# A change to a kernel

A Trainium2 kernel in raw Bass. Each change is traced through the code before it is run; then its result is given, and at the end why.

## The inputs

From the reference program:

~~~python
D_MODEL = 1024
BATCH = 1
SEQ = 256
DEPTH = 2
GRID_W = 64
CTX_LEN = 256
EPS = 1e-6
F32 = jnp.float32
MLA_HEADS = 4
MLA_Q_RANK = 256
MLA_KV_RANK = 128
MLA_NOPE = 64
MLA_ROPE = 32
MLA_V = 64
MLA_QK = MLA_NOPE + MLA_ROPE
Q_BLOCK = 128
ROPE_BASE = 10000.0
HG_HEADS = 4
HG_DK = 64
HG_DV = 64
ML_HEADS = 4
ML_DK = 64
ML_DV = 64
RT_HEADS = 4
RT_DK = 64
RT_DV = 64
CHUNK = 64
N_BRANCH = 4
BRANCH_W = 256
D_FF = 4 * D_MODEL
IN_SIZES = (
    MLA_Q_RANK, MLA_KV_RANK, MLA_ROPE,
    HG_HEADS * HG_DK, HG_HEADS * HG_DV, HG_HEADS * HG_DK, HG_HEADS * HG_DK, HG_HEADS * HG_DV,
    ML_HEADS * ML_DK, ML_HEADS * ML_DK, ML_HEADS * ML_DV, ML_HEADS * ML_DV, 4 * ML_HEADS,
    RT_HEADS * RT_DK, RT_HEADS * RT_DK, RT_HEADS * RT_DV, RT_HEADS * RT_DV,
    N_BRANCH * D_MODEL,
)
IN_WIDTH = sum(IN_SIZES)
kernel_name = 'hybrid_mla_hgrn2_mlstm_retention_dit'
~~~

The reference program's inputs, by name, type and shape:

~~~text
x: float32 [1, 256, 1024]
c: float32 [1, 1024]
ctx: float32 [1, 256, 1024]
c_ctx: float32 [1024]
w_mod: float32 [2, 1024, 6144]
b_mod: float32 [2, 6144]
norm1_g: float32 [2, 1024]
norm2_g: float32 [2, 1024]
w_in: float32 [2, 1024, 7856]
mla_qa_g: float32 [2, 256]
mla_kva_g: float32 [2, 128]
w_uq: float32 [2, 256, 384]
w_ukv: float32 [2, 128, 512]
mla_qn_g: float32 [2, 96]
mla_kn_g: float32 [2, 96]
hg_lb_raw: float32 [2, 256]
hg_norm_g: float32 [2, 64]
ml_gate_b: float32 [2, 16]
ml_norm_g: float32 [2, 64]
rt_decay_logit: float32 [2, 2, 4]
rt_norm_g: float32 [2, 64]
w_branch: float32 [2, 4, 256, 1024]
w_out: float32 [2, 1024, 1024]
w_ff1: float32 [2, 1024, 4096]
w_ff2: float32 [2, 4096, 1024]
~~~

## The kernel

This version passes the check below. Parts that the changes do not touch are left out, as marked.

~~~python
from contextlib import ExitStack
import concourse.bass as bass
from concourse import mybir
ALU = mybir.AluOpType
ACT = mybir.ActivationFunctionType
F32 = mybir.dt.float32
F32R = mybir.dt.float32r
BF16 = mybir.dt.bfloat16
U16 = mybir.dt.uint16
AX_X = mybir.AxisListType.X
P = 128
D = 1024
# ... lines 13 to 16 left out
HEADS = 4
# ... lines 18 to 26 left out
IN_COLS = {
    "ql": (0, 256), "kv": (256, 416),
    "hq": (416, 672), "hv": (672, 928), "hff": (928, 1184), "hfb": (1184, 1440), "hg": (1440, 1696),
# ... lines 30 to 34 left out
FILL = {
# ... lines 36 to 43 left out
    def up(self, event):
        self.count += 1
        self.events[event] = self.count
        return self.sem, 1
    def at(self, event):
        return self.sem, self.reached.get(event, 1)
# ... lines 50 to 72 left out
FIRST = 4
FIRST_TILES = [(name, j) for name in ("hff", "hfb") for j in range(2)]
# ... lines 75 to 78 left out
PARTED = [("in", n) for n in ("hff", "hfb", "hv", "hg", "mq", "mk", "mv", "mo", "rq", "rk", "rv", "rg")]
# ... lines 80 to 97 left out
def ff_block(l, f):
    half, i = divmod(f, 2 * KD)
    return ("ff1", l, KD * half + i) if i < KD else ("ff2", l, i - KD, half)
def ff_product(l, f, j=1):
    kind, _, b, *half = ff_block(l, f)
    return ("f1", l, 2 * b + j) if kind == "ff1" else ("f2", l, b, half[0])
def gate_blocks(l, n, js=range(4)):
    return [key for j in js for key in [("gate", l, n, j)] + extra(l, "gate", (n, j))]
def weight_plan():
    plan = []
    for l in range(DEPTH):
        for n in ("hff", "hfb", "hq", "hv", "hg", "mq", "mk", "mv", "mo", "rq", "rk", "rv", "rg"):
# ... lines 110 to 134 left out
TB = {"mf": (0, 512), "mb": (512, 1024), "pair": (1024, 1024 + 6 * 128)}
NTB = 1792
NTR = 4 * 512 + 512
def build(nc, io, reached):
    with ExitStack() as ctx:
# ... lines 140 to 148 left out
        pair_mask = tb[:, TB["pair"][0]:TB["pair"][1]].bitcast(U16)
# ... lines 150 to 225 left out
        EARLY = unit(4, 4).rearrange("p (h t) -> p h t", h=HEADS)
# ... lines 227 to 229 left out
        PT = [unit(20, n).rearrange("p (h c t) -> p h c t", h=HEADS, c=n) for n in (4, 2)]
# ... lines 231 to 233 left out
        for n, L in enumerate([1, 2, 4, 8, 16, 32, 64, 128]):
# ... lines 235 to 263 left out
        RPTS = [[unit(i) for i in units] for units in ((17, 18, 19), (20, 21, 22), (36, 37, 38), (23, 24, 39))]
# ... lines 265 to 273 left out
        product = signal("product")
# ... lines 275 to 296 left out
        s_hd = signal("hgrn_decayed")
        s_hm = signal("hgrn_masked")
        s_hp = signal("hgrn_probs")
# ... lines 300 to 367 left out
        FW, BW = slice(0, 64), slice(64, P)
# ... lines 369 to 381 left out
        def _(pe):
            turn = [0]
            holder = {}
            def bank(name, fixed=None):
                b = ROTATING + fixed if fixed is not None else turn[0] % ROTATING
                turn[0] += fixed is None
                before = holder.get(b)
                if before is not None and frees:
                    sig, event = frees[before]
                    pe.wait_ge(*signals[sig].at(event))
                holder[b] = name
                new_banks[name] = b
                return PS[b]
# ... lines 395 to 493 left out
            def first_products(l):
# ... lines 495 to 497 left out
                for k in range(KD):
                    pair = k // 2 + 1 if l == 0 and k % 2 == 0 and k // 2 + 1 < FIRST else None
                    if pair:
                        first_rows(pair)
# ... lines 502 to 508 left out
                    if pair:
                        first_columns(pair)
# ... lines 511 to 534 left out
            def spread(key, columns, nt, m=P):
                ps = bank(key)
                for s in range(nt):
                    last = pe.matmul(ps[0:m, s * P:(s + 1) * P], columns[:, s:s + 1].broadcast_to([P, m]),
                                     tab("ident"), start=True, stop=True)
                last.then_inc(*product.up(key))
            def merge(l, n, ms=range(KD)):
                nt = T if l == 0 else LAT
                last_round = 1 if l == 0 else 0
                for m in ms:
                    j, i = divmod(m, 2)
# ... lines 546 to 556 left out
            def branch_turn(n, l, g):
                pe.wait_ge(*s_ov.at(("on", n, l, g)))
                ps = bank(("ot", n, l, g))
                for j in range(2):
                    for i in range(2):
                        last = pe.transpose(ps[:, (2 * j + i) * P:(2 * j + i + 1) * P],
                                            RS[:, g, (2 * i + j) * P:(2 * i + j + 1) * P], tab("ident"))
                last.then_inc(*product.up(("ot", n, l, g)))
            def scores(o, d, h, s, n, queries, start=True, stop=True):
                keys = (EARLY[FW], LATE[BW])[d]
                return pe.matmul(o, keys[:, h, s:s + n], queries, start=start, stop=stop)
            def query(d, h, t, n):
                return (LATE[FW], EARLY[BW])[d][:, h, t:t + n]
            def hgrn_self(l):
                pe.wait_ge(*s_pa.at(("hq", l, 1)))
                if l:
                    pe.wait_ge(*s_hd.at(("kf", l)))
                chunks = [(c, bank(("hl", l, 0, c))) for c in range(4 if l == 0 else 2)]
                for h in range(HEADS):
                    for n in range(2):
                        for c, ps in chunks:
                            d = (c + n + h) % 2
                            if n:
                                pe.wait_ge(*product.at(("self", l, h, c)))
                            last = scores(ps[:, h * P:(h + 1) * P], d, h, c * P, P, query(d, h, c * P, P), n == 0, n == 1)
                            if n == 0:
# ... lines 583 to 589 stand in the diff
                pe.wait_ge(*s_hd.at(("early", l, L)))
                for j in range(HEADS // group):
                    pair = [bank(("hl", l, L, d, j)) for d in range(2)]
                    for i in range(8):
                        h, c = divmod(group * nch * j + i, nch)
                        for x in range(2 if L < 64 else 1):
                            for d, ps in enumerate(pair):
                                y = 64 * (x ^ d)
# ... lines 598 to 604 stand in the diff
                                last = scores(o, d, h, a, 64, q)
                                if i == 7 and (x or L == 64):
                                    last.then_inc(*product.up(("hl", l, L, d, j)))
            def hgrn_cross(l):
                nseg = 2 if l == 0 else 1
                pe.wait_ge(*s_hd.at(("late", l, 128)))
                pe.wait_ge(*s_hd.at(("early", l, 128)))
                for j in range(2):
                    pair = [bank(("h128", l, j, d)) for d in range(2)]
                    for i in range(2):
                        for g in range(nseg):
                            o = (i * nseg + g) * P
                            for d, ps in enumerate(pair):
                                h = 2 * j + i
# ... lines 619 to 624 stand in the diff
                for s in range(2):
                    for n in range(2):
                        for h, ps in enumerate(outs):
                            d = (h + n + s) % 2
                            if n:
                                pe.wait_ge(*product.at(("far", l, s, h)))
                            last = scores(ps[:, s * 256:(s + 1) * 256], d, h, LAT + s * P, P, query(d, h, 0, LAT), n == 0, n == 1)
                            if n == 0:
                                last.then_inc(*product.up(("far", l, s, h)))
                            elif s:
                                last.then_inc(*product.up(("h256", l, h)))
            def hgrn_values(l):
                new_last[("in", l, "rv")] = ("rv", l, 3)
                nt = T if l == 0 else LAT
                rounds = nt // LAT
                done = 0
                for j in range(2):
                    ps = bank(("o", HG, l, j), fixed=j)
                    for i in range(2 * rounds):
                        for step in range(16 // (2 * rounds)):
                            t, k = divmod(done, KD)
                            if k == 0:
                                pv = bank(("rv", l, t))
                            value_step(l, "rv", t, k, pv)
                            done += 1
                        if i + j == 0:
                            pe.wait_ge(*s_hx.at(("x256", l, 3)))
                            pe.wait_ge(*s_hp.at(("pt", l, 32, 1, 1 - l)))
                        other = i + 1 - 2 * (i % 2)
                        blocks = [(PT[l][:, :, i, :], i), (XP1[:, :, other * P:(other + 1) * P], other)]
# ... lines 655 to 658 left out
            def weigh_pair(o, j, blocks, values):
                for n, (scores, s) in enumerate(blocks):
                    for e in range(2):
                        h = 2 * j + e
                        last = pe.matmul(o[64 * e:64 * e + 64], values[:, s, h * HD:(h + 1) * HD], scores[:, h],
# ... lines 664 to 688 left out
            def mlstm_scores(l, h):
# ... lines 690 to 693 left out
                pair = [bank(("lqk", l, h, b)) for b in range(2)]
                for i in range(2):
                    s = slice(i * P, (i + 1) * P)
                    for ps, k, q in ((pair[0], LK[near, j, s], LQ[near, j, 0:LAT]), (pair[1], LK2[far, j, s], LQ2[far, j, :])):
                        last = pe.matmul(ps[:, i * 256:(i + 1) * 256], k, q, start=True, stop=True)
                        if i:
                            last.then_inc(*product.up(("lqk", l, h, 0 if ps is pair[0] else 1)))
# ... lines 701 to 707 left out
            def mlstm(l):
# ... lines 709 to 715 left out
                for h in range(HEADS):
                    for d in range(2):
                        ps = bank(("lM", l, h, d))
                        one = tab("ident")[32 * d:32 * d + 4, 32 * d + h:32 * d + h + 1].broadcast_to([4, P])
# ... lines 720 to 747 left out
            def retention_scores(l, j):
                for b in range(3 if l == 0 else 2):
                    pair = [bank(("rqk", l, 2 * j + e, b)) for e in range(2)]
                    q0 = LAT if b == 2 else 0
                    for i in range(2):
                        s = i if b == 0 else 2 + i
                        for e, ps in enumerate(pair):
# ... lines 755 to 759 left out
            def retention_values(l, j):
                pe.wait_ge(*s_rv.at(("prob", l, 2 * j + 1, 2 if l == 0 else 1)))
                ps = bank(("o", RT, l, j), fixed=j)
                for g in range(2 if l == 0 else 1):
                    o = ps[:, g * LAT:(g + 1) * LAT]
                    keys = range(4) if g == 0 else (4, 5)
                    for b in keys:
                        for e in range(2):
                            h = 2 * j + e
                            pt = RPTS[h][b // 2][:, 256 * (b % 2):256 * (b % 2) + 256]
                            last = pe.matmul(o[64 * e:64 * e + 64], RV[:, b - 2 * g, h * HD:(h + 1) * HD], pt,
# ... lines 771 to 853 left out
            def mla_output(l, j, g, n):
                pe.wait_ge(*s_aa.at(("pt", l, 2 * j + 1, g, 1)))
# ... lines 856 to 864 left out
            def mla_spread(l):
                pe.wait_ge(*s_av.at(("asum", l)))
                for j in range(2):
                    ps = bank(("rb", l, j))
                    for t in range(4 if l == 0 else 2):
                        g, i = divmod(t, 2)
                        for e in range(2):
                            c = 4 * i + 2 * j + e
                            last = pe.matmul(ps[64 * e:64 * e + 64, t * P:(t + 1) * P],
                                             asum[:, g, c:c + 1].broadcast_to([P, HD]), tab("ident"), start=True, stop=True)
                    last.then_inc(*product.up(("rb", l, j)))
            def ff_multiply(l, f):
                nt = T if l == 0 else LAT
                kind, _, b, *half = ff_block(l, f)
# ... lines 879 to 881 left out
                for j in range(width // P):
# ... lines 883 to 885 left out
                    for k in range(kt):
                        if j == 0 and k % (kt // 2) == 0:
                            pe.wait_ge(*s_wlo.at((l, f, k // (kt // 2))))
                        if f % (2 * KD) == KD:
                            pe.wait_ge(*s_f2.at(("hid", l, 16 * half[0] + k)))
# ... lines 891 to 894 left out
            def ff_first(l):
                nt = T if l == 0 else LAT
                tiles = [(f, j, bank(ff_product(l, f, j))) for f in range(2) for j in range(2)]
                for k in range(KD):
# ... lines 899 to 902 left out
                            pe.wait_ge(*s_wlo.at((l, f, k // 4)))
                        pe.matmul(ps[:, 0:nt], w_hi, H_HI[:, k, 0:nt], start=(k == 0), stop=False)
                        pe.matmul(ps[:, 0:nt], w_lo, H_HI[:, k, 0:nt], start=False, stop=False)
                    pe.wait_ge(*s_hl.at(("hl", l, k)))
                    for f, j, ps in tiles:
                        w_hi = ff_parts(l, f)[0].rearrange("p (k c) -> p k c", k=KD)[:, k, j * P:(j + 1) * P]
                        last = pe.matmul(ps[:, 0:nt], w_hi, H_LO[:, k, 0:nt], start=False, stop=(k == KD - 1))
                        if k == KD - 1:
                            last.then_inc(*product.up(ff_product(l, f, j)))
            pe.wait_ge(s_const.sem, 16 * CONSTS)
            for l in range(DEPTH):
                nt = T if l == 0 else LAT
                rounds = range(2 if l == 0 else 1)
                if l == 0:
                    first_rows(0)
                norm_sum(l, 0)
                first_products(l)
                def fill(tiles):
                    for name, j in tiles:
                        proj(l, name, j)
                fill([("hq", 0), ("hq", 1)])
                fill([("hv", j) for j in range(4)])
                hgrn_self(l)
                fill(FILL[0])
                for L in LEVELS:
                    hgrn_level(l, L)
# ... lines 929 to 934 stand in the diff
                fill([("rk", 0), ("rk", 1)])
                mlstm_rows(l)
                hgrn_values(l)
                mlstm_turn(l)
                for j in range(2):
                    proj(l, "rg", j)
                    if j == 0:
                        for i in range(2):
                            branch_sum(HG, l, i)
                merge(l, HG, [0, 1])
                mlstm(l)
                for j in range(2):
                    proj(l, "kv", j)
                for j in range(2):
                    proj(l, "ql", j)
                for g in rounds:
                    branch_turn(ML, l, g)
                merge(l, ML, [0])
                retention_turn(l)
                mla_heads(l)
                retention(l)
                work = work_of(l)
                mla_scores(l, *work[0])
                for j in range(2):
                    branch_sum(RT, l, j)
                for n, (h, g) in enumerate(work):
# ... lines 961 to 982 left out
        def _(sp):
# ... lines 984 to 1016 left out
            for b, pair in ((8, 1), (9, 2), (10, 2), (11, 3)):
                sp.wait_ge(*product.at(("mrow", pair)))
                load_home(b)
            for n in range(3, len(plan)):
                load(n)
                if plan[n][0] == "gate" and plan[n][2:] == (HG, 1):
# ... lines 1023 to 1026 left out
                    sp.wait_ge(*s_hd.at(("early", l, 256)))
# ... lines 1028 to 1049 left out
        def _(act):
# ... lines 1051 to 1066 left out
            def norm(l, w):
# ... lines 1068 to 1070 left out
                if w == 0 and l:
                    part_high(l, ("in", "hff"))
# ... lines 1073 to 1092 left out
                if l == 0 and w == 0:
                    part_high(l, ("in", "hff"))
# ... lines 1095 to 1142 left out
            def hgrn_halves(l):
                act.wait_ge(*s_hp.at(("pt", l, 32, 1, 1 - l)))
                for j in range(2 if l == 0 else 1):
                    for d, (rows, t) in enumerate(((FW, BW), (BW, FW))):
                        ps = read(act, ("hl", l, 64, d, j))
                        freed(("hl", l, 64, d, j), "hgrn_cross", ("x64", l, d, j))
                        o = PT[l][rows].rearrange("p h c t -> p (h c) t")[:, 8 * j:8 * j + 8, t]
# ... lines 1150 to 1184 left out
            def evac(l, name, j):
                nt = T if l == 0 else LAT
                key = (name, l, j)
                if name in ("hff", "hfb"):
                    ps = read(act, key)
                    keys, r = (EARLY, FW) if name == "hff" else (LATE, BW)
                    for i in range(2):
                        src = ps[64 * i:64 * i + 64, :]
                        act.activation(keys[r, 2 * j + i, :], src, ACT.Sigmoid, scale=-1.0)
                        last = act.activation(FT[r, 2 * j + i, :], src, ACT.Sigmoid)
                elif name == "hq":
                    ps = read(act, key)
                    for i in range(2):
                        for queries, r in ((LATE, FW), (EARLY, BW)):
                            last = act.activation(queries[r, 2 * j + i, 0:nt], ps[64 * i:64 * i + 64, 0:nt], ACT.Silu)
                elif name == "hg":
                    ps = read(act, key)
                    last = act.activation(HGT[:, j, 0:nt], ps[:, 0:nt], ACT.Silu)
                elif name == "mq":
                    ps = read(act, key)
                    last = act.activation(LQ[:, j, 0:nt], ps[:, 0:nt], ACT.Copy)
                elif name == "mk":
                    ps = read(act, key)
                    last = act.activation(LK[:, j, :], ps[:, :], ACT.Copy, scale=HD ** -0.5)
                elif name == "mo":
                    ps = read(act, key)
                    last = act.activation(LO[:, j, 0:nt], ps[:, 0:nt], ACT.Sigmoid)
                elif name == "rg":
                    ps = read(act, key)
                    last = act.activation(RG[:, j, 0:nt], ps[:, 0:nt], ACT.Silu)
                else:
                    return
                freed(key, "projected_scalar", key)
                last.then_inc(*s_pa.up(key))
            def hgrn_cross(l):
                n = T if l == 0 else LAT
                for j in range(2):
                    for d in range(2):
                        ps = read(act, ("h128", l, j, d))
                        freed(("h128", l, j, d), "hgrn_cross", ("x128", l, j, d))
# ... lines 1225 to 1230 stand in the diff
                    freed(("h256", l, h), "hgrn_cross", ("x256", l, h))
                    act.activation(XP2[:, h, :], ps[:, :], ACT.Copy).then_inc(*s_hx.up(("x256", l, h)))
            def branch_features(n, l):
                nt = T if l == 0 else LAT
                for j in range(2):
                    ps = read(act, ("o", n, l, j))
                    act.activation(SQ[:, j, 0:nt], ps[:, 0:nt], ACT.Square, scale=HD ** -0.5)\
                        .then_inc(*s_oa.up(("osq", n, l, j)))
                if n == HG:
                    part_high(l, ("gate", HG, 0))
                act.preload_act_table_set("natural_log_exp_and_others")
                for j in range(2):
                    ps = read(act, ("os", n, l, j))
                    freed(("os", n, l, j), "branch_raw", ("oln", n, l, j))
                    act.activation(RS[:, j, 0:nt], ps[:, 0:nt], ACT.Ln, bias=tab("eps")).then_inc(*s_oa.up(("oln", n, l, j)))
                for j in range(2):
                    act.wait_ge(*s_oa.at(("oln", n, l, j)))
                    act.activation(RS[:, j, 0:nt], RS[:, j, 0:nt], ACT.Exp, scale=-0.5).then_inc(*s_oa.up(("ort", n, l, j)))
            def branch_tokens(l):
                rounds = range(2 if l == 0 else 1)
                act.wait_ge(*s_lp.at(("add", l, HEADS - 1)))
                for g in rounds:
                    src = LOT[:, 2 * g:2 * g + 2, :, :].rearrange("p s h f -> p (s h f)")
                    act.activation(SQ[:, g, :], src, ACT.Square).then_inc(*s_oa.up(("osq", ML, l, g)))
                retention_decay(l, 0)
# ... lines 1256 to 1397 left out
            def mla_turned(l, h, g, n):
                s0 = 0 if g == 0 else 2
                for i in range(2):
                    ps = read(act, ("at", l, h, g, i))
                    freed(("at", l, h, g, i), "mla_scalar", ("pt", l, h, g, i))
# ... lines 1403 to 1405 left out
                    act.activation(APT[n % 4][:, s0:4, i * P:(i + 1) * P],
                                   ps[:, :].rearrange("p (s t) -> p s t", s=4)[:, s0:4, :], ACT.Copy)\
                        .then_inc(*s_aa.up(("pt", l, h, g, i)))
# ... lines 1409 to 1413 left out
            retention_decays()
            for l in range(DEPTH):
                nt = T if l == 0 else LAT
                norm(l, 0)
                if l == 0:
                    condition_row_gates()
                part_high(l, ("in", "hq"))
                for name in ("hff", "hfb", "hq"):
                    for j in range(2):
                        evac(l, name, j)
                    if name == "hfb":
                        act.preload_act_table(ACT.Silu)
                    if name == "hff":
                        part_high(l, ("in", "hv"))
                part_high(l, ("in", "hg"))
                part_high(l, ("in", "mq"))
                for j in range(2):
                    evac(l, "hg", j)
                part_high(l, ("in", "mk"))
                for j in range(2):
                    evac(l, "mq", j)
                part_high(l, ("in", "mv"))
                for j in range(2):
                    evac(l, "mk", j)
                part_high(l, ("in", "mo"))
                gate_high(l)
# ... lines 1440 to 1447 stand in the diff
                part_high(l, ("in", "rv"))
                part_high(l, ("in", "rg"))
                branch_features(HG, l)
                for j in range(2):
                    evac(l, "rg", j)
                swap_halves(l)
                merge(l, HG, [0, 1])
                mlstm(l)
                part_high(l, ("in", "ql"))
                branch_tokens(l)
                mla_keys(l)
                part_high(l, ("gate", ML, 0))
                mla_latents(l)
                mla_head_norms(l)
                merge(l, ML, ML_FILL)
                branch_features(RT, l)
                work = work_of(l)
                mla_exp(l, *work[0], 0)
                for n, (h, g) in enumerate(work):
                    if n + 1 < len(work):
                        mla_exp(l, *work[n + 1], n + 1)
                    mla_turned(l, h, g, n)
                    merge(l, RT, rt_fill(l, n))
                for j in range(2):
                    ps = read(act, ("rb", l, j))
                    freed(("rb", l, j), "branch_raw", ("rb", l, j))
# ... lines 1474 to 1494 left out
        def _(dve):
            def norm(l, w):
# ... lines 1497 to 1506 left out
                for k in range(KD):
# ... lines 1508 to 1518 left out
                    if l == 0 and w == 0 and k == 1:
                        part_low(l, ("in", "hff"))
# ... lines 1521 to 1524 left out
            def input_low(l, w, k):
# ... lines 1526 to 1535 left out
                last.then_inc(*s_hl.up((("ml", "hl")[w], l, k)))
# ... lines 1537 to 1580 left out
            def first_modulation(i):
# ... lines 1582 to 1585 left out
                dve.tensor_tensor(m, ps[:, 0:8].rearrange("p (j x s) -> p j x s", j=2, x=2),
                                  b.unsqueeze(3).broadcast_to([P, 2, 2, 2]), ALU.add).then_inc(*s_mod.up(("first", i)))
                dve.wait_ge(*s_mod.at(("first", i)))
                k = slice(2 * i, 2 * i + 2)
                dve.scalar_tensor_tensor(out=coefv[:, 0, 0, k], in0=modv[:, 0, 8 + 2 * i:10 + 2 * i, :], scalar=1.0,
                                         in1=prm(0, "g1")[:, k].unsqueeze(2).broadcast_to([P, 2, 2]),
                                         op0=ALU.add, op1=ALU.mult).then_inc(*s_mod.up(("coef", 0, 0, i)))
                dve.wait_ge(*s_mod.at(("coef", 0, 0, i)))
            def mixer_dot(b):
# ... lines 1595 to 1597 left out
                if b == 12:
                    dve.wait_ge(*s_hd.at(("late", 0, 256)))
                    dve.wait_ge(*s_hd.at(("early", 0, 256)))
# ... lines 1601 to 1639 left out
            def dot_sums(l, b, n):
# ... lines 1641 to 1643 left out
                dve.tensor_tensor(modv[:, l, m, 0:sides], modv[:, l, m, 0:sides],
                                  prm(l, "bmod")[:, m].unsqueeze(2).broadcast_to([P, 2 * n, sides]), ALU.add)\
                    .then_inc(*s_mod.up(("sum", l, b)))
                dve.wait_ge(*s_mod.at(("sum", l, b)))
                for w, scale in ((0, 4), (1, 16)):
                    if l and b <= scale < b + n:
                        dve.scalar_tensor_tensor(out=coefv[:, l, w, :, 0:sides],
                                                 in0=modv[:, l, 24 * w + 8:24 * w + 16, 0:sides], scalar=1.0,
                                                 in1=prm(l, ("g1", "g2")[w]).unsqueeze(2).broadcast_to([P, KD, sides]),
                                                 op0=ALU.add, op1=ALU.mult).then_inc(*s_mod.up(("coef", l, w)))
                        dve.wait_ge(*s_mod.at(("coef", l, w)))
            def modulation(pack):
# ... lines 1656 to 1659 left out
                dve.tensor_tensor(modv[:, l, m, :].rearrange("p (x j) s -> p j x s", j=2),
                                  ps[:, 0:4 * n].rearrange("p (j x s) -> p j x s", j=2, x=n),
                                  prm(l, "bmod")[:, m].rearrange("p (x j) -> p j x", j=2).unsqueeze(3).broadcast_to([P, 2, n, 2]),
                                  ALU.add).then_inc(*s_mod.up(pack))
                for w, scale in ((0, 4), (1, 16)):
                    if (l or w) and b <= scale < b + n:
                        dve.wait_ge(*s_mod.at(pack))
                        if pack[1] + n < scale + 4:
                            continue
                        dve.scalar_tensor_tensor(out=coefv[:, l, w], in0=modv[:, l, 24 * w + 8:24 * w + 16, :], scalar=1.0,
                                                 in1=prm(l, ("g1", "g2")[w]).unsqueeze(2).broadcast_to([P, KD, 2]),
                                                 op0=ALU.add, op1=ALU.mult).then_inc(*s_mod.up(("coef", l, w)))
                        dve.wait_ge(*s_mod.at(("coef", l, w)))
            def evac(l, name, j):
                nt = T if l == 0 else LAT
                key = (name, l, j)
                if name in ("hv", "rv"):
                    ps = read(dve, key)
                    last = dve.tensor_copy({"hv": HV, "rv": RV}[name][:, j, :], ps[:, 0:256])
                elif name == "mv":
                    ps = read(dve, key)
                    dve.memset(LV[:, j, :, HD:HD + 1], 1.0)
                    last = dve.tensor_copy(LV[:, j, :, 0:HD], ps[:, 0:256].rearrange("p (h f) -> p h f", h=HEADS))
                elif name == "rq":
                    ps = read(dve, key)
                    last = dve.tensor_copy(RQ[:, j, 0:nt], ps[:, 0:nt])
                elif name == "rk":
                    ps = read(dve, key)
                    last = dve.tensor_copy(RK[:, j, :], ps[:, :])
                elif name == "mg":
                    ps = read(dve, key)
                    last = dve.tensor_tensor(gates, ps[:, 0:64].rearrange("p (s g) -> p s g", s=4),
                                             prm(l, "gb").unsqueeze(1).broadcast_to([P, 4, 16]), ALU.add)
                else:
                    return
                freed(key, "projected_vector", key)
                last.then_inc(*s_pv.up(key))
            def hgrn_gates(l, name, keys, r):
                oml, lb = lbt[:, 8 + 4 * l:12 + 4 * l], lbt[:, 4:8]
                for j in range(2):
                    dve.wait_ge(*s_pa.at((name, l, j)))
                    for h in (2 * j, 2 * j + 1):
                        dve.tensor_scalar(keys[r, h, :], keys[r, h, :], oml[r, h:h + 1], None, ALU.mult)
                        last = dve.tensor_scalar(FT[r, h, :], FT[r, h, :], oml[r, h:h + 1], lb[r, h:h + 1], ALU.mult, ALU.add)
                last.then_inc(*s_hd.up((("kf", "kf0")[name == "hff"], l)))
            def hgrn_place(l, L):
                if L == 0:
                    if l == 0:
                        dve.wait_ge(s_masks.sem, 16)
                    for c in range(4 if l == 0 else 2):
                        ps = read(dve, ("hl", l, 0, c))
                        freed(("hl", l, 0, c), "hgrn_probs", ("self", l, c))
                        dve.tensor_tensor(PT[l][:, :, c, :], ps[:, :].rearrange("p (h t) -> p h t", h=HEADS),
                                          tab("ident").unsqueeze(1).broadcast_to([P, 4, P]), ALU.mult)\
                            .then_inc(*s_hp.up(("self", l, c)))
                    return
                i = LEVELS.index(L)
                mask = pair_mask[:, i * P:(i + 1) * P].rearrange("p (b two t) -> p b two t", two=2, t=L)
                last = ("self", l, 3 if l == 0 else 1) if L == 1 else ("pt", l, L // 2, 1, 1 - l)
                for j in range(2 if l == 0 else 1):
                    o = PT[l].rearrange("p h c t -> p (h c) t")[:, 8 * j:8 * j + 8]
                    o = o.rearrange("p x (b two t) -> p x b two t", two=2, t=L)
                    for d in range(2):
                        ps = read(dve, ("hl", l, L, d, j))
# ... lines 1724 to 1733 stand in the diff
                if l:
                    dve.wait_ge(*s_hd.at(("kf", l)))
                dve.wait_ge(*s_pa.at(("hq", l, 1)))
                dve.wait_ge(*product.at(("hl", l, 0, 3 if l == 0 else 1)))
                for queries, r, side in ((LATE, FW, "late"), (EARLY, BW, "early")):
                    q = queries[r, :, 0:nt]
                    dve.tensor_tensor(q, q, FT[r, :, 0:nt], ALU.mult).then_inc(*s_hd.up((side, l, 1)))
            def scale(tile, rows, t0, t1, L):
                side = 1 if tile is LATE else 0
                v = tile[rows, :, t0:t1].rearrange("p h (b two t) -> p h b two t", two=2, t=L)[:, :, :, side, :]
                f = F_AT[L][rows, :, t0 // L:t1 // L].rearrange("p h (b two) -> p h b two", two=2)[:, :, :, 1 - side]
                if L == 1:
                    v = v[:, :, :, 0]
                else:
                    f = f.unsqueeze(3).broadcast_to([rows.stop - rows.start, HEADS, (t1 - t0) // (2 * L), L])
                return dve.tensor_tensor(v, v, f, ALU.mult)
            def gate_product(l, L):
                f = F_AT[L].rearrange("p h (b two) -> p h b two", two=2)
                if L > 1:
                    dve.wait_ge(*s_hd.at(("gate", l, L)))
# ... lines 1754 to 1760 stand in the diff
                    dve.wait_ge(*s_hd.at((side, l, L)))
                    rows = slice(0, P) if l == 0 or L < 128 else FW if tile is LATE else BW
                    scale(tile, rows, 0, T if l == 0 else LAT, L).then_inc(*s_hd.up((side, l, 2 * L) if l == 0 or L < 128 else
                                                                                   ("lat" + side, l, 2 * L)))
            def context_decay(l, L):
                for tile, side, rows in ((LATE, "late", BW), (EARLY, "early", FW)):
                    if L > 1:
                        dve.wait_ge(*s_hd.at(("ctx" + side, l, L)))
                    scale(tile, rows, LAT, T, L).then_inc(*s_hd.up(("ctx" + side if L < 128 else side, l, 2 * L)))
            def branch_features(n, l):
                nt = T if l == 0 else LAT
                gain = prm(l, {HG: "hgn", RT: "rtn"}[n])
                gate, name = {HG: (HGT, "hg"), RT: (RG, "rg")}[n]
                for j in range(2):
                    dve.wait_ge(*s_oa.at(("ort", n, l, j)))
                    freed(("o", n, l, j), "branch_normed", ("on", n, l, j))
                    dve.scalar_tensor_tensor(out=RS[:, j, 0:nt], in0=bank_of(("o", n, l, j))[:, 0:nt], scalar=gain,
                                             in1=RS[:, j, 0:nt], op0=ALU.mult, op1=ALU.mult)\
                        .then_inc(*s_ov.up(("on", n, l, j)))
                if n == HG:
                    part_low(l, ("gate", n, 0))
                for j in range(2):
                    dve.wait_ge(*s_ov.at(("on", n, l, j)))
                    dve.wait_ge(*s_pa.at((name, l, 1)))
                    dve.tensor_tensor(OUT[:, n % 2, j, 0:nt], RS[:, j, 0:nt], gate[:, j, 0:nt], ALU.mult)\
                        .then_inc(*s_og.up(("og", n, l, j)))
            def branch_tokens(l):
# ... lines 1788 to 1792 left out
                for g in rounds:
# ... lines 1794 to 1798 left out
                    dve.tensor_tensor(RS[:, g, :].rearrange("p (x f) -> p x f", f=HD),
                                      src.rearrange("p (x f) -> p x f", f=HD),
                                      r.unsqueeze(2).broadcast_to([P, 8, HD]), ALU.mult)\
# ... lines 1802 to 1902 left out
            def mlstm_out(l, h):
                n = 4 if l == 0 else 2
                for d in range(2):
# ... lines 1906 to 1924 left out
                    dve.tensor_tensor(out, o[:, :, 0:HD], t.unsqueeze(2).broadcast_to([P, n, HD]), ALU.mult)\
# ... lines 1926 to 1932 left out
            def retention_turn(l):
                for x, src in enumerate((RQ, RK)):
# ... lines 1935 to 1939 left out
                    dve.tensor_tensor(tmp, ps[:, :].rearrange("p (j t) -> p j t", j=2),
                                      RSIN.unsqueeze(1).broadcast_to([P, 2, LAT]), ALU.mult).then_inc(*s_rv.up(("sin", l, x)))
                    dve.tensor_tensor(v, v, RCOS.unsqueeze(1).broadcast_to([P, 2, LAT]), ALU.mult)\
# ... lines 1943 to 2007 left out
            def mla_turn(l, x, j):
# ... lines 2009 to 2014 left out
                dve.tensor_tensor(tmp, ps[0:QK, :].rearrange("p (j t) -> p j t", j=2),
                                  ASIN.unsqueeze(1).broadcast_to([QK, 2, LAT]), ALU.mult)\
                    .then_inc(*s_av.up(("sin", l, x, j)))
                dve.tensor_tensor(v, v, ACOS.unsqueeze(1).broadcast_to([QK, 2, LAT]), ALU.mult)\
# ... lines 2019 to 2037 left out
                for s in range(nt // LAT):
                    a = slice(s * LAT, (s + 1) * LAT)
                    if s and m == KD - 1 and event[0] == "x":
                        last.then_inc(*s_x.up(("first", *event[1:])))
                    last = dve.scalar_tensor_tensor(out=X[:, m, a], in0=ps[:, a],
                                                    scalar=modv[:, l, 16 + 24 * w + m, s:s + 1], in1=x[:, m, a],
                                                    op0=ALU.mult, op1=ALU.add)
                last.then_inc(*s_x.up(event))
            dve.memset(GP, 0.0)
            dve.memset(lbefore, 0.0)
            dve.memset(FP, 0.0)
            dve.memset(lbt[:, :], 0.0)
            dve.memset(wide, 0.0)
            dve.memset(zero4, 0.0).then_inc(*s_mod.up("zero"))
            dve.wait_ge(s_const.sem, 16 * CONSTS)
            dve.wait_ge(*s_mod.at("zero"))
            dve.tensor_tensor(lbt[:, 0:4], prm(1, "lb"), prm(0, "lb"), ALU.subtract).then_inc(*s_mod.up("lbdiff"))
            for l in range(DEPTH):
                dve.tensor_copy(sm[:, 8 * l:8 * l + 8], prm(l, "dec")).then_inc(*s_rv.up(("deccopy", l)))
            dve.wait_ge(*s_sil.at("lb"))
            dve.tensor_scalar(lbt[:, 8:12], zero4, -1.0, 1.0, ALU.mult, ALU.add)
            dve.tensor_scalar(lbt[:, 12:16], lbt[:, 4:8], -1.0, 1.0, ALU.mult, ALU.add).then_inc(*s_mod.up("oml"))
            dve.wait_ge(*s_mod.at("oml"))
            for l in range(DEPTH):
                nt = T if l == 0 else LAT
                norm(l, 0)
# ... lines 2064 to 2072 stand in the diff
                if l == 0:
# ... lines 2074 to 2079 stand in the diff
                    evac(l, "hv", j)
                hgrn_place(l, 0)
                hgrn_decay0(l)
                part_low(l, ("in", "mq"))
                for L in LEVELS:
                    gate_product(l, L)
                    decay(l, L)
                    if L < 64:
                        hgrn_place(l, L)
                    if l:
                        context_decay(l, L)
                    for name, j in FILL[L]:
                        evac(l, name, j)
                    for name in {1: ("mk",), 4: ("mv",), 16: ("mo",)}.get(L, ()):
                        part_low(l, ("in", name))
                gate_low(l)
                decay(l, 128)
                if l:
                    context_decay(l, 128)
                part_low(l, ("in", "rq"))
                if l == 0:
                    mixer_dot(12)
                part_low(l, ("in", "rk"))
                for name, j in (("rq", 0), ("rq", 1), ("mg", 0)):
                    evac(l, name, j)
                mlstm_gates(l)
                part_low(l, ("in", "rv"))
                for j in range(2):
                    evac(l, "rk", j)
# ... lines 2109 to 2111 left out
                for j in range(4):
                    evac(l, "rv", j)
# ... lines 2114 to 2165 left out
                for f in range(FF_STEPS):
                    kind, _, b, *half = ff_block(l, f)
# ... lines 2168 to 2175 left out
                    else:
                        if f == FF_STEPS - 1 and l + 1 < DEPTH:
                            part_low(l + 1, ("in", "hff"))
                            part_low(l + 1, ("in", "hfb"))
                        if half[0]:
                            dve.wait_ge(*s_x.at(("half", l, 1, b)))
                        if half[0] and b == KD - 1 and l + 1 < DEPTH:
                            sum_square(l + 1, 0, b - 1)
                        residual(l, ("f2", l, b, half[0]), (("half", "x")[half[0]], l, 1, b))
                        if half[0] and 1 < b < KD - 1 and l + 1 < DEPTH:
# ... lines 2186 to 2251 left out
def tables():
# ... lines 2253 to 2266 left out
    def turn(m, start, half):
        for i in range(half):
            m[start + half + i, start + i] = -1
            m[start + i, start + half + i] = 1
# ... lines 2271 to 2281 left out
    for i, a in enumerate(ang):
        for half in range(2):
            r = 64 + 16 * i + 8 * half
# ... lines 2285 to 2295 left out
    for i, L in enumerate(LEVELS[:-1]):
        tb[:, TB["pair"][0] + i * P:TB["pair"][0] + (i + 1) * P] = \
# ... lines 2298 to 2375 left out
~~~

## The check

Each version is built for the chip and then run in the instruction-level simulator with its race detector on. The run must end, and the outputs must be finite and agree with the reference within bounds. A version can fail by a data race, a semaphore race, a deadlock, NaN or inf, wrong values, a read of memory that it has not written, or a refusal by the build. The simulator fills memory that was never written with NaN and refuses most reads of bytes that still belong to an earlier tile.

## Change 1, to the kernel above

~~~diff
--- before.py
+++ after.py
@@ -583,7 +583,35 @@
                                 last.then_inc(*product.up(("self", l, h, c)))
                             elif h == HEADS - 1:
                                 last.then_inc(*product.up(("hl", l, 0, c)))
+            def hgrn_woven(l, L):
+                nch = 4 if l == 0 else 2
+                group = 8 // nch
+                pe.wait_ge(*s_hd.at(("late", l, L)))
+                pe.wait_ge(*s_hd.at(("early", l, L)))
+                for j in range(HEADS // group):
+                    pair = [bank(("hl", l, L, half, j)) for half in range(2)]
+                    for turn_over in range(2):
+                        for i in range(4):
+                            for x in range(2):
+                                for d in range(2):
+                                    half = d ^ turn_over
+                                    if turn_over and i + x == 0:
+                                        pe.wait_ge(*product.at(("woven", l, L, j, 1 - d)))
+                                    h, c = divmod(group * nch * j + 4 * half + i, nch)
+                                    y = 64 * (x ^ d)
+                                    a = c * P + y
+                                    q = query(d, h, a, 64).rearrange("p (b two t) -> p b two t", two=2, t=L)[:, :, 1 - d, :]
+                                    o = pair[half][y:y + 64, P * i + y:P * i + y + 64]
+                                    o = o.rearrange("p (b two t) -> p b two t", two=2, t=L)[:, :, 1 - d, :]
+                                    if L == 1:
+                                        q, o = q[:, :, 0], o[:, :, 0]
+                                    last = scores(o, d, h, a, 64, q)
+                                    if i == 3 and x:
+                                        last.then_inc(*product.up(("hl", l, L, half, j) if turn_over else ("woven", l, L, j, d)))
             def hgrn_level(l, L):
+                if L < 4:
+                    hgrn_woven(l, L)
+                    return
                 nch = 4 if l == 0 else 2
                 group = 8 // nch
                 pe.wait_ge(*s_hd.at(("late", l, L)))
@@ -598,7 +626,6 @@
                                 a = c * P + y
                                 if L < 64:
                                     q = query(d, h, a, 64).rearrange("p (b two t) -> p b two t", two=2, t=L)[:, :, 1 - d, :]
-                                    q = q[:, :, 0] if L == 1 else q
                                     o = ps[y:y + 64, 64 * i + y // 2:64 * i + y // 2 + 32]
                                 else:
                                     q, o = query(d, h, c * P + 64 - y, 64), ps[y:y + 64, 64 * i:64 * i + 64]
@@ -619,6 +646,7 @@
                                 last = scores(ps[:, o:o + P], d, h, (2 * g + d) * P, P, query(d, h, (2 * g + 1 - d) * P, P))
                                 if i == 1 and g == nseg - 1:
                                     last.then_inc(*product.up(("h128", l, j, d)))
+            def hgrn_far(l):
                 pe.wait_ge(*s_hd.at(("late", l, 256)))
                 pe.wait_ge(*s_hd.at(("early", l, 256)))
                 outs = [bank(("h256", l, h)) for h in range(HEADS)]
@@ -929,6 +957,7 @@
                     fill(FILL[L])
                 hgrn_cross(l)
                 fill(FILL[128])
+                hgrn_far(l)
                 gate_products(l)
                 fill([("rq", 0), ("rq", 1)])
                 gate_columns(l)
@@ -1225,6 +1254,8 @@
                         o = XP1[:, 2 * j:2 * j + 2, 0:n].rearrange("p i (g d t) -> p i g d t", d=2, t=P)[:, :, :, d, :]
                         i = ps[:, 0:n].rearrange("p (i g t) -> p i g t", i=2, t=P)
                         act.activation(o, i, ACT.Copy).then_inc(*s_hx.up(("x128", l, j, d)))
+                for name, j in FILL[128]:
+                    evac(l, name, j)
                 part_high(l, ("in", "rq"))
                 for h in range(HEADS):
                     ps = read(act, ("h256", l, h))
@@ -1440,8 +1471,6 @@
                 hgrn_halves(l)
                 evac(l, "mo", 0)
                 hgrn_cross(l)
-                for name, j in FILL[128]:
-                    evac(l, name, j)
                 part_high(l, ("in", "rk"))
                 gate_rows(l)
                 mlstm_gates(l)
@@ -1724,10 +1753,13 @@
                         freed(("hl", l, L, d, j), "hgrn_probs", ("pt", l, L, d, j))
                         if j + d == 0:
                             dve.wait_ge(*s_hp.at(last))
+                        if L < 4:
+                            natural = PT[l].rearrange("p h c t -> p (h c) t")[:, 8 * j + 4 * d:8 * j + 4 * d + 4]
+                            dve.copy_predicated(natural, pair_mask[:, i * P:(i + 1) * P].unsqueeze(1).broadcast_to([P, 4, P]),
+                                                ps[:, :].rearrange("p (x t) -> p x t", x=4)).then_inc(*s_hp.up(("pt", l, L, d, j)))
+                            continue
                         v = [o[:, :, :, 1 - d, :], mask[:, :, 1 - d, :].unsqueeze(1).broadcast_to([P, 8, P // 2 // L, L]),
                              ps[:, :].rearrange("p (x b t) -> p x b t", x=8, t=L)]
-                        if L == 1:
-                            v = [x[:, :, :, 0] for x in v]
                         dve.copy_predicated(*v).then_inc(*s_hp.up(("pt", l, L, d, j)))
             def hgrn_decay0(l):
                 nt = T if l == 0 else LAT
@@ -1754,7 +1786,8 @@
                     dve.wait_ge(*s_hd.at(("ctxearly" if l else "early", l, L)))
                 dve.tensor_tensor(F_AT[2 * L], f[:, :, :, 0], f[:, :, :, 1], ALU.mult).then_inc(*s_hd.up(("gate", l, 2 * L)))
             def decay(l, L):
-                dve.wait_ge(*product.at(("h128", l, 1, 1) if L == 128 else ("hl", l, L, 1, 1 - l)))
+                dve.wait_ge(*product.at(("h128", l, 1, 1) if L == 128 else
+                                         ("hl", l, L, 0 if L < 4 else 1, 1 - l)))
                 if L > 1:
                     dve.wait_ge(*s_hd.at(("gate", l, L)))
                 for tile, side in ((LATE, "late"), (EARLY, "early")):
@@ -2064,9 +2097,7 @@
                 if l == 0:
                     retention_decays()
                 part_low(l, ("in", "hq"))
-                if l:
-                    hgrn_gates(l, "hff", EARLY, FW)
-                else:
+                if l == 0:
                     mixer_dot(8)
                     mixer_dot(9)
                 part_low(l, ("in", "hv"))
@@ -2074,6 +2105,7 @@
                     mixer_dot(10)
                     mixer_dot(11)
                 if l:
+                    hgrn_gates(l, "hff", EARLY, FW)
                     hgrn_gates(l, "hfb", LATE, BW)
                 part_low(l, ("in", "hg"))
                 for j in range(4):
~~~

### Trace

1. The hunks, in order.
- a. New `hgrn_woven` for L = 1, 2: banks ("hl", l, L, half, j), output `pair[half][y:y+64, P*i+y : P*i+y+64]` narrowed to side `1 - d`, new events "woven" on `product`.
- b. `hgrn_level` loses its L == 1 squeeze.
- c. PE `hgrn_cross` is split; `hgrn_far` holds the two 256 waits and the four "h256" banks.
- d. `hgrn_far(l)` is called after `fill(FILL[128])`.
- e, f. ACT's `evac` of FILL[128] moves inside `hgrn_cross`, between the x128 copies and `part_high(("in","rq"))`.
- g. `hgrn_place` for L < 4: `copy_predicated` into PT chunks 8j+4d..8j+4d+3 from the whole `ps[:, :]`, mask [P, 4, P].
- h. `decay` waits on half 0 for L < 4.
- i. `hgrn_gates(l, "hff")` moves after `part_low(("in","hv"))`.

2. Index mapping of a. Layer 0: nch = 4, group = 2, j = 0, 1. Layer 1: nch = 2, group = 4, j = 0. The flat index is 8j + 4·half + i, the same as `8 * j + 4 * d + x` over "(h c)" in the DVE copy. For l = 0, j = 1, half = 1, i = 3: index 15, h = 3, c = 3; columns end at 384 + 64 + 64 = 512, one fp32 bank. For d = 0, `scores` takes EARLY[FW] keys and LATE[FW] queries at side 1; for d = 1, side 0. The old copy wrote `o[..., 1 - d, :]`, so the sides agree with the natural layout.

3. Row tiles into one bank. d = 0 reads partitions 0..63, d = 1 reads 64..127. The Trainium skill, PSUM — Partial Sum Buffer, states that different row tiles may not write one bank at the same time. Turn 0: d = 0 writes bank half 0, d = 1 writes half 1. Turn 1: d = 0 writes half 1, after `product.at(("woven", l, L, j, 1))`, which the last d = 1 matmul of turn 0 raises; d = 1 writes half 0 after ("woven", …, 0). Both waits sit at i + x == 0, ahead of the first crossing write of each direction. Within a turn the two directions never share a bank. Closed by those two waits.

4. Accumulation bits. `scores` defaults to start=True, stop=True. Each matmul overwrites its own columns; the two turns write opposite sides of each 2L block, and a start clears bits, not data. Nothing accumulates, so turn 0's data survives turn 1.

5. Event order. At i = 3, x = 1, turn 1: d = 0 raises ("hl", l, L, 1, j), then d = 1 raises ("hl", l, L, 0, j). Half 0 is the last matmul. `decay` now waits on ("hl", l, L, 0, 1 - l): j = 1 for l = 0, j = 0 for l = 1, the last group in each. The Trainium skill, TensorE: Matmul & The Clock Gate, states that matmuls finish in program order, so all reads of LATE and EARLY at this level are done before `scale` rewrites them. DVE's `read` of each half waits on an event raised by the last write into that bank.

6. Coverage of the bank read in g. Per i, writes land at rows y..y+63, columns 128i+y..128i+y+63: the diagonal 64×64 blocks only, with y ∈ {0, 64} reached through x, both sides through the two turns. Rows 0..63 × columns 128i+64..128i+127, and rows 64..127 × columns 128i..128i+63, are not written under this name. The copy reads all 512 columns on 128 partitions. Is that a read of unwritten memory? In the old version, row half y received columns 64i + y/2 .. +32 only, and the read was `ps[:, :]` whole as well: rows 0..63 × columns 64i+32..64i+63 held older data. The banks are the raw tensors `PS[b]`, not tiles. Before level 1 in layer 0, PE fills rotating banks with the first products, two hq, four hv, four `hgrn_self` banks and then `fill(FILL[0])`; the `hgrn_self` banks are written over all 128 × 512 (`ps[:, h*P:(h+1)*P]`, h = 0..3). The hv projections are read at 0:256 only, but the old gaps spanned columns up to 511 in the same rotation position (old level 1 also took two banks per j, in the same order). So the same physical banks are read, over different gaps. For L = 1, 2, a pair block of width 2L ≤ 4 lies inside a diagonal 64-block, and the mask is built per level from `LEVELS[:-1]`; its formula is left out. The old copy used both sides of this same mask slice over the full 128 columns, with off-diagonal entries facing unwritten gaps, so those mask entries are zero. A predicated copy does not carry the gap values into PT.

7. Operands of g. Output in SBUF, mask U16 broadcast [P, 4, P], one PSUM input, all starting at partition 0, three dims each. The strided matmul output for L = 1 is 32 fp32 elements at step 2, for L = 2 a [16, 2] pattern; counts match `q` (32). The Trainium skill's PSUM page says a strided output sets bits only on its columns, so such a write is measured. Neighbours: the two copies of one j write disjoint chunks. Against the previous level, `s_hp.at(last)` with ("pt", l, L//2, 1, 1-l) is the last copy issued, and that key still exists. Level 4 waits on ("pt", l, 2, 1, 1-l) likewise.

8. Hunks c to f, bank rotation. PE order was h128, h256, FILL[128]; it is now h128 (four), FILL[128], h256 (four). ACT frees in the order x128, FILL[128], x256, which matches. Can a cycle form? PE's fill needs a bank whose holder precedes it; ACT's x128 copies need only the h128 products. ACT's evac then needs the fill product, whose weight halves come from `part_high` and `part_low` of "mo", issued before on ACT and at L = 16 on DVE; the FILL table is left out. `hgrn_far` waits on ("late", l, 256) from `decay(l, 128)`, which needs only ("h128", l, 1, 1). `part_high(("in","rq"))` now follows the evac; PE's rq fill comes after `hgrn_far`, so no loop closes.

9. Does the earlier evac write memory still in use? For "mo" it writes LO; the ("mo", 0) evac already stands before `hgrn_cross`. The fill product is now issued before the 256 waits, so the evac is no longer behind `decay(l, 128)` or the far matmuls, which touch LATE, EARLY and F_AT. The unit layout of LO is left out; the printed lines show no alias. In the other direction `fill` writes only PSUM, through `bank`, which waits on the previous holder. `gate_products` still follows `hgrn_far`.

10. Hunk i. `hgrn_gates("hff")` waits on ACT's ("hff", l, j); it now sits directly before "hfb". The two write rows FW of EARLY and FT against rows BW of LATE and FT: disjoint. "kf0" is raised before "kf" on `s_hd`, as before, and consumers wait on "kf". `part_low("hv")` moving ahead depends on ACT's `part_high("hv")`, issued after the hff evacs, which do not wait on DVE's gates. In layer 0 the `mixer_dot` calls are unchanged.

11. Weighing. No printed line yields a certain fault. The riskiest new access is the second row tile writing the other's bank, closed by the "woven" waits, followed by the whole-bank read in g, held off by the mask and by banks already written in the rotation. A residual risk is a never-written gap or an alias behind the moved evac. The forecast is a pass.

Verdict before the run: it passes the check (chance of passing: 77 in 100).

### Result

The version passed the check. It also gave the right result on a Trainium2 chip.

## Why change 1 passed

A near version failed with a data race:

~~~text
PsumBankConflict: PSUM bank conflict (core 0): PE WRITE(ps4) and the earlier PE WRITE(ps4) both use PSUM bank 4, partitions 64-95, and nothing orders them: the earlier instruction is PE instruction #395 and engine PE is only synchronized with PE instructions through #345. PSUM collision: two Tensor Engine matmuls from different row tiles (stationary operands at SBUF partitions 64 and 0, tiling mode 64x64) write the same PSUM bank quadrant (partitions 64-127 and 64-127) without ordering. The PE array runs different row tiles of one tiling mode concurrently; on trn2 this is NRT error 1004 (PSUM_COLLISION) at 4 or more fp32 columns per matmul and silently wrong sums at 1-2 columns.
[cut]
~~~

From that version to this one (the hunks that bear on the fault; one other is left out):

~~~diff
--- before.py
+++ after.py
@@ -584,8 +584,35 @@
                             elif h == HEADS - 1:
                                 last.then_inc(*product.up(("hl", l, 0, c)))
-            def hgrn_level(l, L):
+            def hgrn_woven(l, L):
                 nch = 4 if l == 0 else 2
                 group = 8 // nch
-                woven = L < 4
+                pe.wait_ge(*s_hd.at(("late", l, L)))
+                pe.wait_ge(*s_hd.at(("early", l, L)))
+                for j in range(HEADS // group):
+                    pair = [bank(("hl", l, L, half, j)) for half in range(2)]
+                    for turn_over in range(2):
+                        for i in range(4):
+                            for x in range(2):
+                                for d in range(2):
+                                    half = d ^ turn_over
+                                    if turn_over and i + x == 0:
+                                        pe.wait_ge(*product.at(("woven", l, L, j, 1 - d)))
+                                    h, c = divmod(group * nch * j + 4 * half + i, nch)
+                                    y = 64 * (x ^ d)
+                                    a = c * P + y
+                                    q = query(d, h, a, 64).rearrange("p (b two t) -> p b two t", two=2, t=L)[:, :, 1 - d, :]
+                                    o = pair[half][y:y + 64, P * i + y:P * i + y + 64]
+                                    o = o.rearrange("p (b two t) -> p b two t", two=2, t=L)[:, :, 1 - d, :]
+                                    if L == 1:
+                                        q, o = q[:, :, 0], o[:, :, 0]
+                                    last = scores(o, d, h, a, 64, q)
+                                    if i == 3 and x:
+                                        last.then_inc(*product.up(("hl", l, L, half, j) if turn_over else ("woven", l, L, j, d)))
+            def hgrn_level(l, L):
+                if L < 4:
+                    hgrn_woven(l, L)
+                    return
+                nch = 4 if l == 0 else 2
+                group = 8 // nch
                 pe.wait_ge(*s_hd.at(("late", l, L)))
                 pe.wait_ge(*s_hd.at(("early", l, L)))
@@ -600,16 +627,9 @@
                                 if L < 64:
                                     q = query(d, h, a, 64).rearrange("p (b two t) -> p b two t", two=2, t=L)[:, :, 1 - d, :]
-                                    q = q[:, :, 0] if L == 1 else q
                                     o = ps[y:y + 64, 64 * i + y // 2:64 * i + y // 2 + 32]
-                                    if woven:
-                                        o = pair[i // 4][y:y + 64, P * (i % 4) + y:P * (i % 4) + y + 64]
-                                        o = o.rearrange("p (b two t) -> p b two t", two=2, t=L)[:, :, 1 - d, :]
-                                        o = o[:, :, 0] if L == 1 else o
                                 else:
                                     q, o = query(d, h, c * P + 64 - y, 64), ps[y:y + 64, 64 * i:64 * i + 64]
                                 last = scores(o, d, h, a, 64, q)
-                                if woven and i % 4 == 3 and x:
-                                    last.then_inc(*product.up(("hl", l, L, i // 4, j) if d else ("woven", l, L, i // 4, j)))
-                                if not woven and i == 7 and (x or L == 64):
+                                if i == 7 and (x or L == 64):
                                     last.then_inc(*product.up(("hl", l, L, d, j)))
             def hgrn_cross(l):
~~~

The weak spot is the woven layout, in which both directions write one PSUM bank. In `scores`, d = 0 takes its keys from `EARLY[FW]` (partitions 0 to 63) and d = 1 from `LATE[BW]` (partitions 64 to 127), so they are two row tiles. The deciding rule is the one step 3 cites, taken for one tiling mode and one bank quadrant: different row tiles may not write there at the same time, and software must order them. The message agrees.

The near version chose `pair[i // 4]` for both values of d, so the directions alternated on one bank with no printed wait. Its message names stationary operands at partitions 64 and 0 writing partitions 64-127 of bank 4. With `y = 64 * (x ^ d)`, those rows are written by (x = 0, d = 1) and by the next matmul, (x = 1, d = 0), likely the pair reported.

Here `half = d ^ turn_over` gives each direction its own bank within a turn. Before the swap, `pe.wait_ge(*product.at(("woven", l, L, j, 1 - d)))` holds each direction until the other's last turn-0 matmul has completed.

The swap makes half 0 the last bank written, so `decay` waits on `0 if L < 4 else 1`; the old wait with this order is not run.

The trace in hindsight. Step 3 decided it. Step 8 is false on the source of the 256 events. In layer 1, `decay(l, 128)` raises ("latlate", l, 256) and ("latearly", l, 256), and the ("late", l, 256) and ("early", l, 256) that `hgrn_far` waits on come from `context_decay(l, 128)`. `decay` also waits on ("gate", l, 128) and on the "late" and "early" events of level 128, not on ("h128", l, 1, 1) alone. Step 6 inferred the mask's zero entries with the formula left out; steps 8 and 9 rested on the left-out FILL table and LO layout. The pass settles, in the simulator, the gap read in `hgrn_place` and the alias doubt behind the moved `evac`; the chip run also gave the right result.

To carry over. When a change makes matmuls of one tiling mode whose stationary operands start at different partitions (here 0 and 64) share a PSUM bank, list the writers per bank and quadrant and find a completion wait or an explicit drain between the two row tiles. After reordering them, recheck which event marks the last matmul for the consumers.
